# A change to a kernel

A Trainium2 kernel in raw Bass. Each change is traced through the code before it is run; then its result is given, and at the end why.

## The inputs

From the reference program:

~~~python
D_MODEL = 2048
BATCH = 1
SEQ = 256
DEPTH = 2
MIX_WIDTH = 2048
CONV_WIDTH = 1024
CONV_KERNEL = 31
MOBA_HEADS = 8
MOBA_HEAD_DIM = 128
MOBA_WIDTH = MOBA_HEADS * MOBA_HEAD_DIM
MOBA_BLOCK = 256
MOBA_TOPK = 3
MOBA_QCHUNK = 32
EVEN_IN = 3 * CONV_WIDTH + 4 * MOBA_WIDTH
DSA_HEADS = 16
DSA_HEAD_DIM = 128
DSA_WIDTH = DSA_HEADS * DSA_HEAD_DIM
Q_LORA = 512
KV_LORA = 256
IDX_HEADS = 16
IDX_DIM = 64
DSA_TOPK_MAX = 256
DSA_QCHUNK = 128
ODD_IN = Q_LORA + KV_LORA + IDX_DIM + IDX_HEADS + DSA_WIDTH
N_EVEN = (DEPTH + 1) // 2
N_ODD = DEPTH // 2
EPS = 1e-6
DEPTH_2 = 1
CHUNK = 64
GDN_HEAD_DIM = 128
GDN_WIDTH = D_MODEL // 2
GDN_HEADS = GDN_WIDTH // GDN_HEAD_DIM
SC_WIDTH = D_MODEL - GDN_WIDTH
GDN_CONV = 4
SC_CONV = 3
FFN_CONV = 3
N_MEM = 256
XATTN_HEADS = 4
XATTN_HEAD_DIM = D_MODEL // XATTN_HEADS
D_FF = ((8 * D_MODEL // 3 + 255) // 256) * 256
N_MIX_IN = 4 * GDN_WIDTH + 2 * GDN_HEADS + 3 * SC_WIDTH
_drawn_inputs = setup_inputs
def setup_inputs(seed=0):
    out = dict(first_inputs(seed))
    for name, value in second_inputs(seed + 1).items():
        if name != "x":
            out[name + "_2"] = value
    return out
def setup_inputs(seed=0):
    import zlib
    import numpy as np
    out = dict(_drawn_inputs(seed))
    spreads = {}
    factors = {'even_norm': 7.387,
     'even_b_glu': 8.0,
     'even_b_dw': 5.939,
     'even_conv_ln_g': 8.0,
     'even_conv_ln_b': 8.0,
     'even_b_pw': 6.928,
     'odd_norm': 4.069,
     'odd_q_norm': 5.566,
     'odd_kv_norm': 8.0,
     'odd_ik_ln_g': 5.506,
     'odd_ik_ln_b': 6.53,
     'mix_norm_2': 3.703,
     'gdn_out_norm_2': 34.821,
     'xattn_norm_2': 8.0,
     'mem_norm_2': 8.0,
     'ffn_norm_2': 21.149,
     'final_norm_2': 7.853}
    for name, (base, spread) in spreads.items():
        noise = np.random.default_rng([zlib.crc32(name.encode()), seed]).standard_normal(out[name].shape)
        drawn = base * np.exp(spread * noise) if base else spread * noise
        out[name] = jnp.asarray(drawn.astype(out[name].dtype))
    for name, factor in factors.items():
        out[name] = (out[name] * factor).astype(out[name].dtype)
    return out
~~~

## The kernel

This version passes the check below. Parts that the changes do not touch are left out, as marked.

~~~python
from contextlib import ExitStack, contextmanager
import numpy as np
import concourse.bass as bass
from concourse import mybir
F32 = mybir.dt.float32
F32R = mybir.dt.float32r
ACT = mybir.ActivationFunctionType
ALU = mybir.AluOpType
AX_X = mybir.AxisListType.X
P = 128
T = 256
TT = T // P
D = 2048
KT = D // P
EPS = 1e-6
NEG = -1.0e30
CW = 1024
CT = CW // P
TAPS = 31
HEADS = 8
# ... lines 21 to 28 left out
CHUNK = 64
N_MEM = 256
XH = 4
X_SCALE = (D // XH) ** -0.5
XT = D // XH // P
# ... lines 34 to 37 left out
WIDE = 4 * P
V_AHEAD = 7
NORMS = ("even_norm", "odd_norm", "mix_norm", "x_norm", "mem_norm", "ffn_norm")
# ... lines 41 to 43 left out
ACC = 2
STG = 4
PAD = 4
class Seg:
    def __init__(self, name, units, kt, staged=False, wide=False):
        self.name, self.units, self.kt, self.staged, self.wide = name, units, kt, staged, wide
        self.gated = name in ("e_gt", "e_bgate", "e_agate", "o_gate0", "o_gate1", "g_z")
        self.paired = staged or self.gated or name in ("e_k", "e_q", "o_iq", "o_q", "g_c", "x_q", "x_k")
        self.kq = kt // 4
        self.k0 = 8 if name in ("e_out", "g_out") else 0
        self.per_chunk = 2 if wide else max(2, 2 * KT // kt)
def segments():
    s = [Seg("e_gt", 8, 16), Seg("e_val", 8, 16, True), Seg("e_k", 8, 16),
         Seg("e_q", 8, 16), Seg("e_v", 8, 16, wide=True), Seg("e_bgate", 8, 16),
         Seg("e_agate", 8, 16), Seg("e_pw", 8, 8, True), Seg("e_out", 16, 16, wide=True),
         Seg("o_small", 8, 16), Seg("o_gate0", 8, 16), Seg("o_iq", 8, 4),
         Seg("o_gate1", 8, 16), Seg("o_q", 16, 4), Seg("o_out", 16, 16, wide=True),
         Seg("g_qkv", 24, 16, True), Seg("g_ab", 2, 16), Seg("g_z", 8, 16),
# ... lines 62 to 64 left out
    for p, (_, tiles) in enumerate(FFN_PARTS):
        s += [Seg(f"f_up{p}", 2 * tiles, 16, True), Seg(f"f_down{p}", 16, tiles, wide=True)]
    n = c = f = w = paired = gated = 0
    st = STG
    for g in s:
        g.n0, g.s0, g.c0, g.d0, g.f0, g.w0 = n, st, c, paired, f, w
# ... lines 71 to 73 left out
        g.g0 = gated
        gated += g.units if g.gated else 0
        paired += g.units if g.paired else 0
        st += g.units if g.staged else 0
# ... lines 78 to 80 left out
class Chain:
    def __init__(self, eng, sem):
        self.eng, self.sem, self.n, self.reg = eng, sem, 0, None
# ... lines 84 to 90 left out
    def loop(self, first, end, step):
        n0 = self.n
        with self.eng.Fori(first, end) as i:
# ... lines 94 to 98 left out
def param_rows(a):
# ... lines 100 to 111 left out
    dw = a["even_w_dw"].rearrange("a j (m p) -> (a j m) p", p=P)
    tables += [[("dw", dw[0:P])], [("dw_rest", dw[P:TAPS * CT])]]
    loads, cols = [], {}
    for t, table in enumerate(tables):
        r = 0
        for name, src in table:
# ... lines 118 to 123 left out
class Steps:
    def __init__(self):
        self.count, self.place, self.order = {}, {}, []
        add = self.add
# ... lines 128 to 138 left out
        both, first, second = (0, 1), (0,), (1,)
# ... lines 140 to 174 left out
    def of(self, eng, first=0):
        return [(name, key) for e, name, key in self.order if e == eng][first:]
def build(nc, a, out):
    S = segments()
    order = list(S.values())
    loads, COL, TABLES = param_rows(a)
    base = (nc.sbuf_base + 31) // 32 * 32
    at = [0]
# ... lines 183 to 188 left out
    KB = 1024
# ... lines 190 to 205 left out
    prm = place("prm", [P, TABLES * P])
# ... lines 207 to 209 left out
    eps = place("eps", [P, 1])
    rstd = place("rstd", [P, T])
    part = place("part", [P, 2, TT, 4])
    root = place("root", [P, 2, TT])
# ... lines 214 to 219 left out
    SCR = at[0]
    at[0] += 8 * KB + 256
    AR = at[0]
    xs = place("xs", [P, 2, TT, WIDE], off=SCR)
    rows = place("rows", [P, TABLES, P], off=AR + 8 * KB)
    sig = place("sig", [P, CT, T], off=AR)
    conv = place("conv", [P, CT, T], off=AR)
# ... lines 227 to 232 left out
    bg = place("bg", [P, HEADS, T], off=AR + 32 * KB)
# ... lines 234 to 271 left out
    for i, (name, k) in enumerate((("abt", TT * 16), ("beta", TT * GH), ("lg", TT * GH), ("at", TT * GH), ("sp", TT * GH),
                                   ("gcum", TT * GH), ("eg", TT * GH), ("dl", TT * GH), ("kf0", TT * GH),
                                   ("kf1", TT * GH), ("bg", TT * GH), ("tot", TT * 2 * GH), ("alog", GH), ("dtb", GH))):
# ... lines 275 to 281 left out
    for hh in range(2):
        tiles = {}
        for i, name in enumerate(tile_names):
# ... lines 285 to 293 left out
    memin = place("memin", [P, TT, D], off=AR)
    xv = place("xv", [P, TT, D], off=AR)
# ... lines 296 to 303 left out
    gain_out = place("gain_out", [P, D], off=H_OFF)
# ... lines 305 to 307 left out
    def p_slot(a_):
        return (a_ - A_ODD) % 3 if A_ODD <= a_ < A_X else a_ % 2
    def p_tile(a_):
# ... lines 311 to 321 stand in the diff
             "idx_ready", "relu_ready", "idx_added", "top_ready", "ql_ready", "ql_drained", "vd_ready", "vd_drained",
             "qkv_silu", "masks_ready", "state_zero", "gdn_pe", "gdn_act", "gdn_dve", "gdn_loaded",
             "mem_loaded", "mem_scaled", "ffn_silu", "ffn_prod", "act_ready",
             "act_chain", "dve_chain", "pool_chain"]
    sem = {n: nc.alloc_semaphore(n) for n in names}
# ... lines 327 to 338 left out
    seg_of_narrow = {g.f0 + j: (g, j) for g in order if not g.wide for j in range(g.units)}
    H_GROUPS = {"conv": 0, "qe": 2, "ya": 4, "cq": 6, "cq_again": 7, "gate": 8, "gdn": 12, "xattn": 16}
# ... lines 341 to 348 left out
    def emptied(g, units, add=0):
        return (sem["summed"], g.d0 + units + add) if g.paired else (sem["drained"], g.f0 + units + add)
    def gated_tile(g, jj):
        to, first = {"e_gt": (sig, 0), "e_bgate": (bg, 0), "e_agate": (ag, 0), "o_gate0": (gate, 0), "o_gate1": (gate, 8),
                     "g_z": (gz, 0)}[g.name]
        return flat(to[:, bass.ds(jj + first, 1), :])
    def wview(w, g, k0=0):
        return w.rearrange("(k p) n -> p k n", p=P)[:, k0:k0 + g.kt, :]
    def chunk_src(g, c, k):
        cols2 = g.per_chunk * P
        w1, w2 = a["even_w_in"][0], a["w_mix_in_2"][0]
        start = {"e_gt": (w1, CW), "e_val": (w1, 0), "e_q": (w1, 3 * CW), "e_k": (w1, 4 * CW),
                 "e_v": (w1, 5 * CW), "e_bgate": (w1, 6 * CW), "e_agate": (w1, 2 * CW),
                 "e_pw": (a["even_w_pw"][0], 0), "e_out": (a["even_w_out"][0], 0),
                 "o_gate0": (a["odd_w_in"][0], Q_LORA + KV_LORA + IDX_DIM + IDX_HEADS),
                 "o_gate1": (a["odd_w_in"][0], Q_LORA + KV_LORA + IDX_DIM + IDX_HEADS + 8 * P),
                 "o_iq": (a["odd_w_iq"][0], 0), "o_q": (a["odd_w_qb"][0], 0), "o_out": (a["odd_w_out"][0], 0),
                 "g_qkv": (w2, 0), "g_z": (w2, 3 * CW), "g_b": (w2, 4 * CW + 2 * GH),
                 "g_c": (w2, 5 * CW + 2 * GH), "g_h": (w2, 6 * CW + 2 * GH), "g_out": (a["w_mix_out_2"][0], 0),
                 "x_q": (a["w_xq_2"][0], 0), "x_k": (a["w_xk_2"][0], 0)}
        if g.name == "e_gt" and isinstance(k, int) and k == 0:
            return [(slice(u * P, (u + 1) * P), wview(w1, g)[:, :, CW + u * P:CW + (u + 1) * P]) for u in range(2)]
        if g.name in start:
            w, col = start[g.name]
            return [(slice(0, cols2), wview(w, g)[:, :, bass.ds(k * cols2 + col, cols2)])]
        if g.name == "o_small":
            v = wview(a["odd_w_in"][0], g)
            if k < 3:
                return [(slice(0, cols2), v[:, :, k * cols2:(k + 1) * cols2])]
            c0 = Q_LORA + KV_LORA
            return [(slice(0, 64), v[:, :, c0:c0 + 64]), (slice(64, 128), v[:, :, c0:c0 + 64]),
                    (slice(128, 144), v[:, :, c0 + 64:c0 + 80])]
        if g.name == "g_ab":
            return [(slice(u * P, u * P + GH), wview(w2, g)[:, :, 4 * CW + u * GH:4 * CW + (u + 1) * GH]) for u in range(2)]
        raise ValueError(g.name)
    def wide_src(g, i, b):
        where = {"e_v": (a["even_w_in"][0], 5 * CW, 0), "e_out": (a["even_w_out"][0], 0, 0), "o_out": (a["odd_w_out"][0], 0, 0),
                 "g_out": (a["w_mix_out_2"][0], 0, 0), "x_v": (a["w_xv_2"][0], 0, 0), "x_out": (a["w_xo_2"][0], 0, 0)}
        where |= {f"f_down{p}": (a["w_ffn_down_2"][0], 0, t0) for p, (t0, _) in enumerate(FFN_PARTS)}
# ... lines 388 to 393 left out
    steps = Steps()
    def after(eng, name, *key):
        e, n = steps.place[name, key]
# ... lines 397 to 403 stand in the diff
        t, r, name, src = row
        if name in ("ik_g", "ik_b"):
            for half in range(2):
                eng.dma_start(rows[r:r + 1, t, 64 * half:64 * half + 64], src).then_inc(sem[loaded_], 16)
        else:
            eng.dma_start(rows[r:r + src.shape[0], t, :], src).then_inc(sem[loaded_], 16)
    block = ctx.enter_context(nc.Block())
# ... lines 411 to 418 stand in the diff
                sp.wait_ge(sem["lo_ready"], g.n0 + 4 * i + 2 * b - 2)
            elif c >= RING:
                sp.wait_ge(sem["lo_ready"], ends[c - RING])
            slot = c % RING
            if g.wide:
                to = flat(ring[slot])[:, 0:2 * g.kq * WIDE].rearrange("p (k n) -> p k n", n=WIDE)
                sp.dma_start(to, wide_src(g, i, b)).then_inc(loaded[slot], 16)
                return
            if g.name.startswith("f_up"):
                srcs = [(slice(0, 2 * P), ffn_src(g, i, b))]
            else:
                srcs = chunk_src(g, c, 2 * i + b)
            for n, (cols, src) in enumerate(srcs):
                done = sem["first_loaded"] if g is order[0] and not looped and i == b == n == 0 else loaded[slot]
                sp.dma_start(chunk(slot, g)[:, :, cols], src).then_inc(done, 16)
        for g in order:
# ... lines 435 to 440 left out
            if g is order[0]:
                for row in other_tables:
                    load_rows(sp, row, "tables_loaded")
            if g.chunks > 2:
                with sp.Fori(1, g.chunks // 2) as i:
                    for b in range(2):
                        load(g, i, b, True)
        for c in range(4):
            cols = slice(c * WIDE, (c + 1) * WIDE)
            for t, scaler in enumerate(("dve", "act")):
                sp.wait_ge(sem["out_scaled_" + scaler], c + 1)
                sp.dma_start(out[0, t * P:(t + 1) * P, cols], x[:, t, cols]).then_inc(sem["stored"], 16)
        sp.wait_ge(sem["stored"], 8 * 16)
    @block.gpsimd
    def _(pool):
        ch = Chain(pool, sem["pool_chain"])
        pool.memset(ones[:], 1.0)
        pool.memset(eps[:], EPS)
        ch.link(pool.memset(ident[:], 0.0))
        ch.link(pool.affine_select(out=ident[:], in_=ident[:], compare_op=ALU.not_equal, fill=1.0, base=0,
                                   pattern=[[-1, P]], channel_multiplier=1))
# ... lines 462 to 468 stand in the diff
        for half in range(2):
            k = slice(8 * half, 8 * half + 8)
            pool.tensor_copy(whi[0][:, k, :], chunk(0, order[0])[:, k, 0:P]).then_inc(sem["first_hi"], 1)
        def load_uk(h):
            if h >= UKS:
                pool.wait_ge(sem["ql_ready"], h - UKS + 1)
            pool.dma_start(uk[:, h % UKS, :], a["odd_w_uk"][0, h]).then_inc(uk_loaded[h % UKS], 16)
        def load_uv(h):
# ... lines 477 to 482 stand in the diff
        for h in range(UKS):
            load_uk(h)
        for h in range(UVS, UVS + V_AHEAD):
# ... lines 486 to 491 left out
        pool.dma_start(gain1[:], a["final_norm"].unsqueeze(0).to_broadcast([P, D])).then_inc(sem["gain1_loaded"], 16)
        pool.wait_ge(sem["ht_ready"], 8 * 3)
        def select(m, cols, pattern, base_, mult, fill=0.0, op=ALU.is_ge):
            v = mat[m][:, cols]
# ... lines 496 to 499 left out
        first, second, both = slice(0, CHUNK), slice(CHUNK, P), slice(0, P)
# ... lines 501 to 506 left out
        select("block_sum", first, [[0, CHUNK]], CHUNK - 1, -1)
# ... lines 508 to 522 left out
        for p, (_, tiles) in enumerate(FFN_PARTS):
# ... lines 524 to 527 left out
            with ch.loop(0, tiles // 2, 1) as i:
                pool.wait_ge(sem["ffn_silu"], i + BODY0[p] + 1)
                pool.wait_ge(sem["posted"], 4 * i + up.s0 + 4)
# ... lines 531 to 539 left out
        pool.dma_start(gain_out[:], a["final_norm_2"].unsqueeze(0).to_broadcast([P, D])).then_inc(sem["gain_out_loaded"], 16)
# ... lines 541 to 562 left out
    def _(pe):
        mm = nc.tensor.matmul
        def unit(g, j, n, i=None, rhs=None, tiles_ready=None, norm=None, read=None):
            slot, m = n % WHL, width(g, j)
            k0 = n if i is None else n + WHL * i
            pe.wait_ge(*((sem["first_lo"], 1) if i is None and n == 0 else (sem["lo_ready"], k0 + 1)))
            if i is not None:
                pe.wait_ge(*emptied(g, n - g.n0 - ACC + 1, WHL * i))
            elif g.f0 + j >= ACC:
                before, at = seg_of_narrow[g.f0 + j - ACC]
                pe.wait_ge(*emptied(before, at + 1))
            cat = h_cat if rhs is None else rhs
            o = bank(g, n)
            for step in range(g.kt):
# ... lines 577 to 585 left out
                first, end = step == 0, step == g.kt - 1
# ... lines 587 to 598 left out
        def seg(name, tiles_ready=None, rhs=None, also=None, norm=None, read=None):
            g = S[name]
            straight = g.units % 4 != 0 or g.name == "o_small" or also
            for j in range(g.units if straight else 4):
                unit(g, j, g.n0 + j, None, rhs, tiles_ready if j == 0 else None, norm if j == 0 else None,
                     read if j == g.units - 1 else None)
                if also:
                    also(j)
            if not straight and g.units > 4:
                with pe.Fori(1, g.units // 4) as i:
                    for b in range(4):
                        unit(g, None, g.n0 + b, i, rhs)
        def wide_unit(g, j, cat, tiles_ready, act0, norm=None):
# ... lines 612 to 614 left out
            for t in range(TT):
# ... lines 616 to 618 left out
                for kk in range(g.kq):
# ... lines 620 to 626 left out
                    first, end = step == 0, step == g.kt - 1
# ... lines 628 to 664 left out
        def tables_beside(j):
            if j == 0:
                pe.wait_ge(sem["tables_loaded"], 16 * (len(other_tables) + 2))
                for t in range(1, TABLES):
                    ins = turn_rows(t, ps[PRM_BANK + t // 4][:, (t % 4) * P:(t % 4 + 1) * P])
                ins.then_inc(sem["tables_turned"], 1)
        pe.wait_ge(sem["consts_ready"], 1)
        pe.wait_ge(sem["gain_loaded"], 16)
        nc.tensor.transpose(ps[1][:, 0:GAIN], rows[0:GAIN, 0, :], ident[0:GAIN, 0:GAIN]).then_inc(sem["rows_turned"], 1)
        turn_first(0)
        pe.wait_ge(sem["params_loaded"], 16 * (len(first_table) - 1))
        turn_rows(0, ps[PRM_BANK]).then_inc(sem["rows_turned"], 1)
# ... lines 677 to 698 left out
        def e_heads_beside(u0):
            def also(j):
                u_ = u0 + j
                if u_ == 1:
                    pe.wait_ge(sem["quarter_clear"], 1)
                if 1 <= u_ <= HEADS:
                    h = u_ - 1
                    if h >= 2:
                        pe.wait_ge(sem["masked"], h - 1)
                    e_scores(h, ps[2 + h % 2]).then_inc(sem["scores_ready"], 1)
                if 3 <= u_ < 3 + HEADS:
                    turn_p(u_ - 3)
                if 4 <= u_ < 4 + HEADS:
                    h = u_ - 4
                    pe.wait_ge(sem["pt_ready"], h + 1)
                    if h >= 2:
                        pe.wait_ge(sem["o_drained"], h - 1)
                    e_values(h, h).then_inc(sem["o_ready"], 1)
                if u_ == 10:
                    pe.wait_ge(sem["conv_total"], 1)
                    pe.wait_ge(sem["masked"], HEADS - 1)
                    mm(ps[2][:, 0:T], ones[:], xsq[:], start=True, stop=True).then_inc(sem["conv_mean"], 1)
                if u_ == 12:
                    pe.wait_ge(sem["conv_total"], 2)
                    pe.wait_ge(sem["masked"], HEADS)
                    mm(ps[3][:, 0:T], ones[:], xsq[:], start=True, stop=True).then_inc(sem["conv_var"], 1)
            return also
# ... lines 726 to 761 left out
        seg("o_gate1", also=index_beside, read="tiles_read")
# ... lines 763 to 822 left out
        A, B, C = (lambda hh: ps[2 + hh]), (lambda hh: ps[4 + hh]), (lambda hh: ps[6 + hh])
# ... lines 824 to 905 left out
        def kv_turn(t, hh):
# ... lines 907 to 910 left out
            else:
                pe.wait_ge(sem["posted"], S["g_b"].s0 + 8)
# ... lines 913 to 1035 left out
        wide_seg("x_out", tiles_ready=H_GROUPS["xattn"], first=2)
        turn_first(5)
        for p in range(3):
            seg(f"f_up{p}", norm=5 if p == 0 else None)
            wide_seg(f"f_down{p}", cat=act_cat, act0=BODY0[p])
# ... lines 1041 to 1048 stand in the diff
            c = g.c0 + (n - g.n0) // g.per_chunk
            act.wait_ge(loaded[c % RING], 16 * loads_to[c] + (0 if i is None else 16 * i))
            if i is not None or n >= WHL:
                act.wait_ge(sem["acc_ready"], kn - WHL + 1)
# ... lines 1053 to 1059 left out
        def drain(g, n, i=None):
# ... lines 1061 to 1063 left out
            act.wait_ge(sem["acc_ready"], kn + 1)
            jj = j if i is None else j + 4 * i
            src = bank(g, n)[:, T:2 * T] if g.paired else bank(g, n)[:, 0:T]
# ... lines 1067 to 1073 stand in the diff
                act.wait_ge(sem["posted"], ks - STG + 1)
                ins = af(stage[:, s % STG, PAD:PAD + T], src, ACT.Copy)
            elif g.name in ("e_k", "e_q"):
                ins = af({"e_k": ke, "e_q": qe}[g.name][:, at_j, :].rearrange("p a t -> p (a t)"), src, ACT.Copy)
            elif g.name == "o_small":
                if j < QT:
                    ins = af(cq[:, j, :], src, ACT.Copy)
                elif j < QT + CKT:
                    ins = af(ckv[:, j - QT, :], src, ACT.Copy)
                elif j == 6:
                    ins = af(ik[:], src, ACT.Copy)
                else:
                    ins = af(iw[0:IDX_HEADS, :], src[0:IDX_HEADS], ACT.Copy, scale=(IDX_HEADS * IDX_DIM) ** -0.5)
            elif g.name == "x_q":
                if j >= 2 * XT:
                    act.wait_ge(sem["scores_ready"], A_X + j // XT - 1)
                ins = af(xq[:, j % (2 * XT):j % (2 * XT) + 1, :].rearrange("p a t -> p (a t)"), src, ACT.Copy)
            elif g.name == "x_k":
                ins = af(xk[:, at_j, :].rearrange("p a t -> p (a t)"), src, ACT.Copy)
            elif g.name == "g_c":
                ins = af(ysc[:, at_j, :].rearrange("p a t -> p (a t)"), src, ACT.Copy)
            elif g.name == "g_ab":
                ins = af(ab[j][0:GH, :], src[0:GH], ACT.Copy)
            elif g.name in ("o_iq", "o_q"):
                ins = af({"o_iq": iq, "o_q": qo}[g.name][:, at_j, :].rearrange("p a t -> p (a t)"), src, ACT.Copy)
            else:
                raise ValueError(g.name)
            ins.then_inc(sem["drained"], 1)
        def gate_function(g, j, i=None):
# ... lines 1103 to 1105 left out
            if g.name == "e_gt":
                ins = af(v, v, ACT.Sigmoid, bias=col("b_glu", CT + jj))
            else:
                ins = af(v, v, ACT.Silu)
            ins.then_inc(sem["gated"], 1)
        gates_done = {g.name: 0 for g in order if g.gated}
# ... lines 1112 to 1115 left out
        def col(name, j=0):
            return prm[:, bass.ds(j + COL[name], 1)]
        def split_to(n1):
            for n in range(st["split"], n1):
# ... lines 1120 to 1122 left out
        def drain_to(n1):
            for n in range(st["drained"], n1):
                drain(seg_of_unit[n][0], n)
            st["drained"] = max(st["drained"], n1)
        def late_silu(i):
            act.wait_ge(sem["posted"], S["g_qkv"].s0 + 4 * i + 4)
            v = qkv[:, bass.ds(4 * i, 4), :].rearrange("p a t -> p (a t)")
            af(v, v, ACT.Silu).then_inc(sem["qkv_silu"], 1)
        def seg(name, late=None, unrolled=False, tail=None):
            g = S[name]
            straight = g.units % 4 != 0 or g.name == "o_small" or unrolled or g.per_chunk > 2 or g.gated
            for j in range(g.units if straight else 4):
                split_to(g.n0 + j + 1)
                drain_to(g.n0 + j + 1 - LAG)
                if tail is not None and j < 4:
                    functions_to(tail, max(gates_done[tail], LAG + 2 + j))
                if g.gated and j > LAG:
                    functions_to(name, j - LAG)
                if late:
                    late(0, j)
            if not straight and g.units > 4:
                with act.Fori(1, g.units // 4) as i:
                    for b in range(4):
                        split(g, None, g.n0 + b, i)
                        drain(g, g.n0 + b - LAG, i)
                        if late:
                            late(i, b)
                st["split"], st["drained"] = g.n0 + g.units, g.n0 + g.units - LAG
# ... lines 1151 to 1163 left out
        def square(tile, which, t, c):
            if st["squared"] >= 2:
                act.wait_ge(sem["squared"], st["squared"] - 1)
            af(dump[:, st["squared"] % 2, :], tile, ACT.Square, accum_out=part[:, which, t, c:c + 1]).then_inc(sem["squared"], 1)
# ... lines 1168 to 1183 left out
        def table_for_roots():
            af(root[:, 0, :], root[:, 0, :], ACT.Sqrt)
        def deviation(count, which=0):
            act.wait_ge(sem["totalled"], count)
            af(root[:, which, :], root[:, which, :], ACT.Sqrt, bias=eps[:], scale=1.0 / D).then_inc(sem["std_ready"], 1)
        def scaled(k, source, c):
            if c >= 2:
                act.wait_ge(sem["turned"], 8 * norm_at[k] + 2 * c - 2)
            af(xs[:, c % 2, 1, :], source[:, 1, c * WIDE:(c + 1) * WIDE], ACT.Copy, scale=tok_rstd[:, 1:2])\
                .then_inc(sem["scaled_act"], 1)
        def hi(k, p):
            act.wait_ge(sem["turned"], 8 * norm_at[k] + p + 1)
            b = turned_tiles(k, p)
            for kk in range(2):
                ins = af(h_hi[:, 2 * b + kk, :], turn_bank(k, p)[:, kk * T:(kk + 1) * T], ACT.Copy,
                         scale=col(NORMS[k], 2 * b + kk))
            ins.then_inc(sem["ht_hi"], 1)
        def norm(k, source, roots, free):
# ... lines 1202 to 1204 left out
            for c in range(5):
                if c < 4:
                    scaled(k, source, c)
                if c >= 1:
                    if k == 0 and c == 1:
                        act.wait_ge(sem["params_ready"], 1)
# ... lines 1211 to 1214 left out
                    hi(k, 2 * c - 2), hi(k, 2 * c - 1)
        def h_round(group0, groups, source, ready, tile0=0):
            for q in range(groups):
# ... lines 1218 to 1232 stand in the diff
            seg(name, tail="e_gt" if name == "e_val" else None)
        wide_seg("e_v", v_drain)
        section("e_bgate", 3)
        v_drain(1)
        def exp_step(a_):
            act.wait_ge(sem["max_ready"], a_ + 1)
            for qt in range(TT):
                v, k = p_tile(a_)[:, qt, :], p_slot(a_)
                ins = af(v, v, ACT.Exp, bias=small[:, k, qt:qt + 1], accum_out=small[:, k, 2 + qt:3 + qt])
            ins.then_inc(sem["exp_done"], 1)
        def pt_step(a_, pt, src, used, h):
# ... lines 1244 to 1246 left out
            af(pt[:, a_ % 2].rearrange("p a t -> p (a t)"), src[:], ACT.Copy).then_inc(sem["pt_ready"], 1)
        def e_heads_beside(u0):
            def also(i, b):
                u_ = u0 + 4 * i + b
                if 4 <= u_ < 4 + HEADS:
                    exp_step(u_ - 4)
                if 6 <= u_ < 6 + HEADS:
                    h = u_ - 6
                    pt_step(h, pe_pt, ps[4 + h % 2], sem["o_ready"], h)
                if u_ == 14:
                    act.wait_ge(sem["conv_centred"], 1)
                    act.wait_ge(sem["o_ready"], HEADS)
                    af(csq[:], conv[:], ACT.Square).then_inc(sem["conv_sq"], 1)
                if u_ == 15:
                    act.wait_ge(sem["conv_var"], 1)
                    af(rstd[:], ps[3][:, 0:T], ACT.Sqrt, bias=eps[:], scale=1.0 / CW).then_inc(sem["conv_std"], 1)
            return also
        seg("e_bgate", e_heads_beside(0), unrolled=True)
        seg("e_agate", e_heads_beside(8), unrolled=True, tail="e_bgate")
        agate, pw, e_out = S["e_agate"], S["e_pw"], S["e_out"]
        split_to(pw.n0 + 1)
        drain_to(agate.n0 + 6)
        act.wait_ge(sem["conv_normed"], 1)
        for c in range(CT):
            af(conv[:, c, :], conv[:, c, :], ACT.Silu, bias=col("cln_b", c), scale=col("cln_g", c)).then_inc(sem["conv_silu"], 1)
        drain_to(agate.n0 + 7)
        functions_to("e_agate", 6)
        def conv_round(q):
            act.wait_ge(sem["agate_read"], q + 1)
            h_round(H_GROUPS["conv"] + q, 1, lambda _: conv[:, 4 * q:4 * q + 4],
                    lambda _: act.wait_ge(sem["conv_silu"], 4 * q + 4), 4 * q)
        def qe_round(q):
# ... lines 1279 to 1281 left out
            h_round(H_GROUPS["qe"] + q, 1, lambda _: qe[:, 4 * q:4 * q + 4], lambda _: None, CT + 4 * q)
        def ya_round(q):
            if q == 0:
                act.wait_ge(sem["acc_ready"], pw.n0 + 8)
            h_round(H_GROUPS["ya"] + q, 1, lambda _: ya[:, 4 * q:4 * q + 4],
                    lambda _: act.wait_ge(sem["posted"], pw.s0 + 4 * q + 4), 4 * q)
# ... lines 1288 to 1292 left out
        functions_to("e_agate", 8)
# ... lines 1294 to 1305 left out
        split_to(S["o_gate0"].n0 + 2)
        drain_to(S["o_gate0"].n0)
        af(osq[:, 0:QT], cq[:], ACT.Square)
        act.wait_ge(*emptied(S["o_small"], 8))
        af(osq[:, QT:QT + CKT], ckv[:], ACT.Square).then_inc(sem["cq_sq"], 1)
        def key_beside(i, b):
            if 4 * i + b == 2:
                act.wait_ge(sem["cq_stat"], 1)
                af(orq[:, 0, :], ps[2][:, 0:T], ACT.Sqrt, bias=eps[:], scale=1.0 / Q_LORA)
                af(orq[:, 1, :], ps[3][:, 0:T], ACT.Sqrt, bias=eps[:], scale=1.0 / KV_LORA).then_inc(sem["cq_std"], 1)
            if 4 * i + b == 4:
                act.wait_ge(sem["ik_var"], 1)
                af(rstd[:], ps[5][:, 0:T], ACT.Sqrt, bias=eps[:], scale=1.0 / IDX_DIM).then_inc(sem["ik_std"], 1)
# ... lines 1319 to 1384 left out
        A, B, C = (lambda hh: ps[2 + hh]), (lambda hh: ps[4 + hh]), (lambda hh: ps[6 + hh])
# ... lines 1386 to 1468 left out
        def ysc_round(q):
            af(h_hi[:, CT + 4 * q:CT + 4 * q + 4], ysc[:, 4 * q:4 * q + 4], ACT.Copy).then_inc(sem["hhi_ready"], 1)
# ... lines 1471 to 1485 left out
        for j in range(g.units):
# ... lines 1487 to 1494 left out
            if j == 6:
                act.wait_ge(sem["rstd_ready"], 5)
                af(memin[:, 1, :], memin[:, 1, :], ACT.Copy, scale=tok_rstd[:, 1:2]).then_inc(sem["mem_scaled"], 1)
# ... lines 1498 to 1555 left out
        for p in range(3):
            bodies = FFN_PARTS[p][1] // 2
            def gate_silu(i):
                act.wait_ge(sem["posted"], 4 * i + S[f"f_up{p}"].s0 + 2)
# ... lines 1560 to 1562 left out
                af(flat(fsg[:]), flat(cvg[:]), ACT.Silu).then_inc(sem["ffn_silu"], 1)
# ... lines 1564 to 1581 left out
        for c in range(4):
            act.wait_ge(sem["gained"], 8 + 2 * c + 2)
            v = x[:, 1, c * WIDE:(c + 1) * WIDE]
            af(v, v, ACT.Copy, scale=tok_rstd[:, 1:2]).then_inc(sem["out_scaled_act"], 1)
    @block.vector
    def _(dve):
        ch = Chain(dve, sem["dve_chain"])
        tt, stt = nc.vector.tensor_tensor, nc.vector.scalar_tensor_tensor
        st = {"split": 1, "posted": 0}
# ... lines 1591 to 1610 left out
        def conv_to(src, o, n_taps, weight):
            for tap in range(n_taps):
                win = src[:, PAD - n_taps + 1 + tap:PAD - n_taps + 1 + tap + T]
# ... lines 1614 to 1620 left out
        def post(g, n, i=None):
# ... lines 1622 to 1625 left out
            at_j = bass.ds(jj % (2 * XT) if g.name == "x_q" else jj, 1)
            dve.wait_ge(sem["drained"], g.f0 + jj + 1)
# ... lines 1628 to 1634 left out
            if g.name == "e_val":
                dve.wait_ge(sem["gated"], jj + 1)
# ... lines 1637 to 1648 left out
            elif g.name == "g_h":
                dve.wait_ge(sem["posted"], g.s0 + jj)
# ... lines 1651 to 1654 left out
            elif g.name == "e_pw":
                dve.wait_ge(sem["gated"], S["e_agate"].g0 + jj + 1)
# ... lines 1657 to 1659 left out
            ins.then_inc(sem["posted"], 1)
# ... lines 1661 to 1669 left out
        def seg(name, also=None, links=0, unrolled=False):
            g = S[name]
            straight = g.units % 4 != 0 or g.name == "o_small" or unrolled or g.per_chunk > 2
            for j in range(g.units if straight else 4):
                split_to(g.n0 + j + 1)
                post_to(g.n0 + j + 1 - LAG)
                if also:
                    also(j // 4, j % 4)
            if not straight and g.units > 4:
                with ch.loop(1, g.units // 4, links) as i:
                    for b in range(4):
                        split(g, None, g.n0 + b, i)
                        post(g, g.n0 + b - LAG, i)
                        if also:
                            also(i, b)
                st["split"], st["posted"] = g.n0 + g.units, g.n0 + g.units - LAG
# ... lines 1686 to 1696 left out
        def gain(table, c, squared, gained):
            for t in range(TT):
                dve.wait_ge(sem["squared"], squared + t + 1)
                cols = slice(c * WIDE, (c + 1) * WIDE)
                tt(x[:, t, cols], x[:, t, cols], table[:, cols], ALU.mult).then_inc(sem["gained"], 1)
# ... lines 1702 to 1708 left out
        def total(squared, which=0):
            dve.wait_ge(sem["squared"], squared)
            return nc.vector.tensor_reduce(root[:, which, :], part[:, which], AX_X, ALU.add)
        def inverse(count, rstd, which=0):
            dve.wait_ge(sem["std_ready"], count)
# ... lines 1714 to 1726 left out
        def first_rest(half):
            k = slice(8 * half, 8 * half + 8)
            dve.wait_ge(sem["first_hi"], half + 1)
            tt(wlo[0][:, k, :], chunk(0, order[0])[:, k, 0:P], whi[0][:, k, :].bitcast(F32), ALU.subtract)\
                .then_inc(sem["lo_ready" if half else "first_lo"], 1)
        def turned_rows(k, source):
# ... lines 1733 to 1739 left out
            if k == 0:
                dve.wait_ge(sem["rows_turned"], 2)
# ... lines 1742 to 1745 left out
        def norm(k, source, roots):
            total(SQUARES[k]).then_inc(sem["totalled"], 1)
# ... lines 1748 to 1750 left out
        def h_rest(group0, q, source, tile0=0):
            dve.wait_ge(sem["hhi_ready"], group0 + q + 1)
            t = slice(tile0 + 4 * q, tile0 + 4 * q + 4)
            tt(h_lo[:, t], source, h_hi[:, t].bitcast(F32),
               ALU.subtract).then_inc(sem["h_ready"], 1)
        dve.sem_inc(sem["posted"], STG)
        dve.sem_inc(sem["hi_ready"], 1)
        nc.vector.memset(stage[:], 0.0)
        def copy_params(tables):
            for t in tables:
                r0, r = (GAIN if t == 0 else 0), COL["rows", t]
                ins = nc.vector.tensor_copy(prm[:, t * P + r0:t * P + r], ps[PRM_BANK + t // 4][:, (t % 4) * P + r0:(t % 4) * P + r])
            ins.then_inc(sem["params_ready"], 1)
        def tables_beside(i, b):
            if 4 * i + b == 4:
                dve.wait_ge(sem["tables_turned"], 1)
# ... lines 1767 to 1773 stand in the diff
        dve.wait_ge(sem["rstd_ready"], 1)
        dve.wait_ge(sem["params_ready"], 1)
        turned_rows(0, x)
        seg("e_gt", tables_beside, unrolled=True)
# ... lines 1778 to 1785 stand in the diff
                    if tap == 0:
                        dve.wait_ge(sem["posted"], S["e_val"].s0 + c + 1)
                        ins = nc.vector.tensor_scalar(o, win, w, col("b_dw", c), ALU.mult, ALU.add)
                    else:
                        dve.wait_ge(sem["conv_tap"], n - 1)
# ... lines 1791 to 1800 stand in the diff
            post_to(g.n0 + j + 1 - LAG)
            e_v_taps(j // 4, j % 4)
        def mask_step(a_, bias, scale, bank_=None):
            dve.wait_ge(sem["scores_ready"], a_ + 1)
            if a_ >= 2:
                dve.wait_ge(sem["pt_turned"], a_ - 2 if A_ODD <= a_ < A_X else a_ - 1)
            src = (ps[2 + a_ % 2] if bank_ is None else bank_)[:]
            if bias is None:
                ins = nc.vector.tensor_scalar(flat(p_tile(a_)), src, scale, None, ALU.mult)
            else:
                ins = stt(flat(p_tile(a_)), src, scale, flat(bias[:]), ALU.mult, ALU.add)
# ... lines 1812 to 1817 left out
            k = p_slot(a_)
            ch.link(nc.vector.reciprocal(small[:, k, 4:6], small[:, k, 2:4]))
            tt(p_tile(a_), p_tile(a_), small[:, k, 4:6].unsqueeze(2).to_broadcast([P, TT, T]),
               ALU.mult).then_inc(sem["p_ready"], 1)
# ... lines 1822 to 1828 stand in the diff
                    dve.wait_ge(sem["emptied"], 4)
                    for bank_ in (2, 3):
                        ins = nc.vector.memset(ps[bank_][:, P:T], 0.0)
                    ins.then_inc(sem["quarter_clear"], 1)
# ... lines 1833 to 1839 stand in the diff
                if 5 <= u_ < 5 + HEADS:
                    scale_step(u_ - 5)
                if 7 <= u_ < 7 + HEADS:
                    h = u_ - 7
                    dve.wait_ge(sem["o_ready"], h + 1)
                    dve.wait_ge(sem["gated"], S["e_bgate"].g0 + h + 1)
                    tt(qe[:, h, :], ps[6 + h % 2][:, 0:T], bg[:, h, :], ALU.mult).then_inc(sem["o_drained"], 1)
                if u_ == 14:
                    dve.wait_ge(sem["conv_sq"], 1)
                    channel_sum(csq)
                if u_ == 13:
                    dve.wait_ge(sem["conv_mean"], 1)
                    ch.link(nc.vector.tensor_scalar(psq[:], ps[2][:, 0:T], 1.0 / CW, None, ALU.mult))
                    mean = psq[:].unsqueeze(1).to_broadcast([P, CT, T])
                    tt(conv[:], conv[:], mean, ALU.subtract).then_inc(sem["conv_centred"], 1)
                if u_ == 15:
                    dve.wait_ge(sem["conv_std"], 1)
                    ch.link(nc.vector.reciprocal(rstd[:], rstd[:]))
                    dve.wait_ge(sem["conv_centred"], 1)
                    tt(conv[:], conv[:], rstd[:].unsqueeze(1).to_broadcast([P, CT, T]), ALU.mult)\
                        .then_inc(sem["conv_normed"], 1)
            return also
        seg("e_bgate", e_heads_beside(0), unrolled=True)
        seg("e_agate", e_heads_beside(8), unrolled=True)
        pw, e_out = S["e_pw"], S["e_out"]
        split_to(pw.n0 + 1)
        post_to(S["e_agate"].n0 + 7)
        split_to(pw.n0 + 2)
        h_rest(H_GROUPS["conv"], 0, conv[:, 0:4])
        split_to(pw.n0 + 3)
        h_rest(H_GROUPS["conv"], 1, conv[:, 4:8])
        section("e_pw")
        seg("e_pw", lambda i, b: h_rest(H_GROUPS["qe"], 4 * i + b - 1, qe[:, 16 * i + 4 * b - 4:16 * i + 4 * b], CT)
# ... lines 1873 to 1883 left out
        def key_beside(i, b):
            if 4 * i + b == 2:
                dve.wait_ge(sem["cq_stat"], 1)
                dve.wait_ge(*emptied(S["o_small"], 8))
# ... lines 1888 to 1893 stand in the diff
                    ins = stt(ckv[:, t, :], ckv[:, t, :], col("kv_norm", t), orq[:, 1, :], ALU.mult, ALU.mult)
                ins.then_inc(sem["ckv_normed"], 1)
                for t in range(QT):
# ... lines 1897 to 1925 left out
        seg("o_gate0", key_beside, unrolled=True)
        seg("o_iq")
        seg("o_gate1", index_beside, unrolled=True)
# ... lines 1929 to 1950 left out
        dve.wait_ge(sem["gated"], S["o_gate1"].g0 + 8)
# ... lines 1952 to 1971 left out
        total(SQUARES[2]).then_inc(sem["totalled"], 1)
# ... lines 1973 to 1976 left out
        tt(root[:, 1, :], root[:, 1, :], tok_rstd1[:], ALU.mult).then_inc(sem["totalled"], 1)
# ... lines 1978 to 1982 left out
        A, B, C = (lambda hh: ps[2 + hh]), (lambda hh: ps[4 + hh]), (lambda hh: ps[6 + hh])
# ... lines 1984 to 2093 left out
        def o_gate(t):
            dve.wait_ge(sem["gated"], S["g_z"].g0 + 8)
            after(dve, "o_turn", t)
            for hh in range(2):
                v, cols = slice(4 * hh, 4 * hh + 4), slice(t * P, (t + 1) * P)
# ... lines 2099 to 2123 left out
        dve.wait_ge(sem["posted"], S["g_qkv"].s0 + 24)
# ... lines 2125 to 2152 left out
        for j in range(g.units):
# ... lines 2154 to 2156 left out
            if j == 5:
                total(SQUARES[4], 1).then_inc(sem["totalled"], 1)
# ... lines 2159 to 2167 left out
        total(SQUARES[3]).then_inc(sem["totalled"], 1)
# ... lines 2169 to 2233 left out
        total(SQUARES[6]).then_inc(sem["totalled"], 1)
# ... lines 2235 to 2261 left out
~~~

## The check

Each version is built for the chip and then run in the instruction-level simulator with its race detector on. The run must end, and the outputs must be finite and agree with the reference within bounds. A version can fail by a data race, a semaphore race, a deadlock, NaN or inf, wrong values, a read of memory that it has not written, or a refusal by the build. The simulator fills memory that was never written with NaN and refuses most reads of bytes that still belong to an earlier tile.

## Change 1, to the kernel above

~~~diff
--- before.py
+++ after.py
@@ -311,11 +311,11 @@
         return p_third[:] if p_slot(a_) == 2 else pe_p[:, p_slot(a_)]
     ps = [nc.alloc_psum_tensor(f"ps{i}", [P, 512], F32) for i in range(8)]
     acc = ps[0:ACC]
-    names = ["params_loaded", "tables_loaded", "tables_turned", "x_loaded0", "x_loaded1", "gain_loaded", "first_loaded", "first_hi", "first_lo", "consts_ready", "rows_turned", "params_ready",
+    names = ["params_loaded", "tables_loaded", "tables_turned", "x_loaded00", "x_loaded01", "x_loaded10", "x_loaded11", "gain_loaded", "first_loaded", "first_hi", "first_lo", "consts_ready", "rows_turned", "params_ready",
              "hi_ready", "lo_ready", "acc_ready", "drained", "summed", "gated", "posted",
              "row_ready", "emptied", "squared", "gained", "totalled", "std_ready", "rstd_ready", "scaled_dve", "scaled_act", "turned",
              "ht_hi", "ht_ready", "tiles_read", "agate_read", "hhi_ready", "h_ready", "x_normed", "gain1_loaded", "gain_out_loaded",
-             "conv_tap", "quarter_clear", "conv_total", "conv_mean", "conv_centred", "conv_sq", "conv_var", "conv_std", "conv_normed", "conv_silu",
+             "conv_tap", "pool_tap", "quarter_clear", "conv_total", "conv_mean", "conv_centred", "conv_sq", "conv_var", "conv_std", "conv_normed", "conv_silu",
              "scores_ready", "masked", "max_ready", "exp_done", "p_ready", "pt_turned", "pt_ready",
              "o_ready", "o_drained", "out_scaled_dve", "out_scaled_act", "stored",
              "cq_sq", "cq_stat", "cq_std", "cq_normed", "ik_sq", "ik_var", "ik_std", "ckv_normed", "iw_turned", "iw_ready",
@@ -397,7 +397,7 @@
         eng.wait_ge(sem["gdn_" + e], n)
     ctx = ExitStack()
     first_table = [row for row in loads if row[0] == 0]
-    HALF, GAIN = P // 2, D // P
+    GAIN = D // P
     assert COL["even_norm"] == 0 and first_table[0][2] == "even_norm"
     other_tables = [row for row in loads if row[0] != 0]
     def load_rows(eng, row, loaded_):
@@ -411,8 +411,9 @@
     UNITS = order[-1].n0 + order[-1].units
     @block.sync
     def _(sp):
-        for t in range(TT):
-            sp.dma_start(x[0:HALF, t, :], a["x"][0, t * P:t * P + HALF]).then_inc(sem[f"x_loaded{t}"], 16)
+        for h in range(2):
+            cols = slice(h * D // 2, (h + 1) * D // 2)
+            sp.dma_start(x[:, 0, cols], a["x"][0, 0:P, cols]).then_inc(sem[f"x_loaded0{h}"], 16)
         def load(g, i, b, looped):
             c = g.c0 + b if looped else g.c0 + 2 * i + b
             if looped:
@@ -462,7 +463,6 @@
         ch.link(pool.memset(causal[:], 0.0))
         pool.affine_select(out=causal[:], in_=causal[:], compare_op=ALU.is_ge, fill=NEG, base=0,
                            pattern=[[P, TT], [-1, T]], channel_multiplier=1).then_inc(sem["consts_ready"], 1)
-        load_rows(pool, first_table[0], "gain_loaded")
         for row in first_table[1:]:
             load_rows(pool, row, "params_loaded")
         pool.wait_ge(sem["first_loaded"], 16)
@@ -477,6 +477,18 @@
             if h >= UVS:
                 pool.wait_ge(sem["vd_ready"], h - UVS + 1)
             pool.dma_start(uv[:, h % UVS], a["odd_w_uv"][0, h].rearrange("(c p) d -> p c d", p=P)).then_inc(uv_loaded[h % UVS], 16)
+        pool.wait_ge(sem["params_ready"], 3)
+        for n in range(2 * TAPS):
+            c, tap = n % 2, n // 2
+            o, win = conv[:, c, :], u[:, c, tap:tap + T]
+            w = prm[:, c + COL["dw"] + tap * CT:c + COL["dw"] + tap * CT + 1]
+            if tap == 0:
+                pool.wait_ge(sem["posted"], S["e_val"].s0 + c + 1)
+                ins = pool.tensor_scalar(o, win, w, prm[:, c + COL["b_dw"]:c + COL["b_dw"] + 1], ALU.mult, ALU.add)
+            else:
+                pool.wait_ge(sem["pool_tap"], n - 1)
+                ins = pool.scalar_tensor_tensor(o, win, w, o, ALU.mult, ALU.add)
+            ins.then_inc(sem["pool_tap"], 1)
         pool.wait_ge(sem["acc_ready"], S["o_gate1"].n0 + 8)
         for h in range(UVS):
             load_uv(h)
@@ -1041,8 +1053,10 @@
     @block.scalar
     def _(act):
         af = nc.scalar.activation
-        for t in range(TT):
-            act.dma_start(x[HALF:P, t, :], a["x"][0, t * P + HALF:(t + 1) * P]).then_inc(sem[f"x_loaded{t}"], 16)
+        load_rows(act, first_table[0], "gain_loaded")
+        for h in range(2):
+            cols = slice(h * D // 2, (h + 1) * D // 2)
+            act.dma_start(x[:, 1, cols], a["x"][0, P:2 * P, cols]).then_inc(sem[f"x_loaded1{h}"], 16)
         st = {"split": 1, "drained": 0, "squared": 0}
         def split(g, j, n, i=None):
             slot, m, kn = n % WHL, width(g, j), (n if i is None else n + 4 * i)
@@ -1067,7 +1081,9 @@
             at_j = bass.ds(jj, 1)
             if g.gated:
                 if g.name == "e_bgate":
-                    act.wait_ge(sem["conv_tap"], 2 * TAPS * (j // 2 + 1))
+                    act.wait_ge(sem["pool_tap"], 2 * TAPS)
+                if j >= 2:
+                    act.wait_ge(sem["conv_tap"], 2 * TAPS * (j // 2))
                 ins = af(gated_tile(g, jj), src, ACT.Copy)
             elif g.staged:
                 s, ks = g.s0 + j, g.s0 + j + (0 if i is None else 4 * i)
@@ -1218,15 +1234,19 @@
                 ready(q)
                 af(h_hi[:, tile0 + 4 * q:tile0 + 4 * q + 4], source(q), ACT.Copy).then_inc(sem["hhi_ready"], 1)
         act.wait_ge(sem["consts_ready"], 1)
-        af(part[:, 1, 0, 0:1], eps[:], ACT.Sqrt)
+        af(root[:, 1, 0:1], eps[:], ACT.Sqrt)
+        for n, (h, t) in enumerate(((0, 0), (0, 1), (1, 0), (1, 1))):
+            act.wait_ge(sem[f"x_loaded{t}{h}"], 16)
+            if n >= 2:
+                act.wait_ge(sem["squared"], 2 * n - 2)
+            af(xs[:, n % 2].rearrange("p t n -> p (t n)"), x[:, t, h * D // 2:(h + 1) * D // 2], ACT.Square,
+               accum_out=part[:, 0, t, h:h + 1]).then_inc(sem["squared"], 2)
+        st["squared"] = 8
+        act.wait_ge(sem["totalled"], 1)
+        act.wait_ge(sem["squared"], 8)
         for t in range(TT):
-            act.wait_ge(sem[f"x_loaded{t}"], 32)
-            act.wait_ge(sem["squared"], 4 * t)
-            af(xs[:].rearrange("p a t n -> p (a t n)"), x[:, t, :], ACT.Square, accum_out=root[:, 0, t:t + 1])\
-                .then_inc(sem["squared"], 4)
-        st["squared"] = 8
-        act.wait_ge(sem["squared"], 8)
-        af(root[:, 0, :], root[:, 0, :], ACT.Sqrt, bias=eps[:], scale=1.0 / D).then_inc(sem["std_ready"], 1)
+            ins = af(root[:, 0, t:t + 1], part[:, 0, t, 1:2], ACT.Sqrt, bias=part[:, 1, t, 0:1], scale=1.0 / D)
+        ins.then_inc(sem["std_ready"], 1)
         norm(0, x, 1, None)
         act.wait_ge(sem["params_ready"], 2)
         for name in ("e_gt", "e_val", "e_k", "e_q"):
@@ -1767,7 +1787,9 @@
                 copy_params(range(1, TABLES))
                 dve.wait_ge(sem["params_ready"], 3)
                 ch.link(nc.vector.memset(u[:, :, 0:TAPS - 1], 0.0))
-        dve.sem_inc(sem["totalled"], 1)
+        dve.wait_ge(sem["squared"], 4)
+        nc.vector.tensor_scalar(part[:, 1, :, 0], part[:, 0, :, 0], 1.0 / D, EPS, ALU.mult, ALU.add)\
+            .then_inc(sem["totalled"], 1)
         dve.wait_ge(sem["rows_turned"], 1)
         nc.vector.tensor_copy(prm[:, 0:GAIN], ps[1][:, 0:GAIN]).then_inc(sem["params_ready"], 1)
         inverse(1, tok_rstd).then_inc(sem["rstd_ready"], 1)
@@ -1778,8 +1800,8 @@
         def conv_taps(first, per_unit, from_unit=0):
             def also(i, b):
                 at = 4 * i + b - from_unit
-                for n in range(first + at * per_unit, min(first + (at + 1) * per_unit, CT * TAPS)) if at >= 0 else ():
-                    two, tap = n // (2 * TAPS), n % (2 * TAPS) // 2
+                for n in range(first + at * per_unit, min(first + (at + 1) * per_unit, (CT - 2) * TAPS)) if at >= 0 else ():
+                    two, tap = n // (2 * TAPS) + 1, n % (2 * TAPS) // 2
                     c = 2 * two + n % 2
                     o, win = conv[:, c, :], u[:, c, tap:tap + T]
                     w = prm[:, c + COL["dw"] + tap * CT:c + COL["dw"] + tap * CT + 1]
@@ -1791,10 +1813,10 @@
                         ins = stt(o, win, w, o, ALU.mult, ALU.add)
                     ins.then_inc(sem["conv_tap"], 1)
             return also
-        seg("e_val", conv_taps(0, 7, 4), unrolled=True)
-        seg("e_k", conv_taps(28, 7), unrolled=True)
-        seg("e_q", conv_taps(84, 7), unrolled=True)
-        e_v_taps = conv_taps(140, 8)
+        seg("e_val", conv_taps(0, 6, 6), unrolled=True)
+        seg("e_k", conv_taps(12, 6), unrolled=True)
+        seg("e_q", conv_taps(60, 6), unrolled=True)
+        e_v_taps = conv_taps(108, 7)
         g = S["e_v"]
         for j in range(g.units):
             split_to(g.n0 + j + 1)
@@ -1822,7 +1844,7 @@
         def channel_sum(tiles):
             nc.vector.tensor_reduce(xsq[:], tiles[:].rearrange("p c t -> p t c"), AX_X, ALU.add).then_inc(sem["conv_total"], 1)
         def e_heads_beside(u0):
-            taps = conv_taps(204, 11)
+            taps = conv_taps(164, 6)
             def also(i, b):
                 u_ = u0 + 4 * i + b
                 if u_ == 0:
@@ -1833,7 +1855,8 @@
                 if u_ < 4:
                     taps(0, b)
                 if u_ == 9:
-                    dve.wait_ge(sem["conv_tap"], TAPS * CT)
+                    dve.wait_ge(sem["conv_tap"], TAPS * (CT - 2))
+                    dve.wait_ge(sem["pool_tap"], 2 * TAPS)
                     channel_sum(conv)
                 if 4 <= u_ < 4 + HEADS:
                     mask_step(u_ - 4, causal, MOBA_SCALE)
@@ -1888,6 +1911,7 @@
                 ch.link(nc.vector.tensor_scalar(ikt[:], ps[4][:, 0:T], 1.0 / IDX_DIM, None, ALU.mult))
                 ch.link(tt(ik[:], ik[:], ikt[:], ALU.subtract))
                 tt(ikt[:], ik[:], ik[:], ALU.mult).then_inc(sem["ik_sq"], 1)
+            if 4 * i + b == 3:
                 dve.wait_ge(sem["cq_std"], 1)
                 ch.link(nc.vector.reciprocal(orq[:], orq[:]))
                 for t in range(CKT):
~~~

### Trace

1. The diff in order.
 - Names: `x_loaded0/1` become four semaphores; `pool_tap` is added.
 - `HALF` goes.
 - SP loads x token tile 0 as two column halves, on `x_loaded00` and `x_loaded01`.
 - Pool drops the gain row load and gains a loop of 62 taps on `conv[:, 0:2]`, counted by `pool_tap`.
 - ACT takes the gain row load and x token tile 1.
 - ACT `drain` for gated segments: the `conv_tap` wait is rewritten.
 - ACT opening: four half squares into `part[:, 0]`, then two Sqrt into `root[:, 0]`.
 - DVE opening: `part[:, 1, :, 0]` computed, `totalled` +1.
 - DVE `conv_taps`: channels 2 to 7 only; starts become 0, 12, 60, 108, 164.
 - DVE `channel_sum` wait: `conv_tap` 186 and `pool_tap` 62.
 - DVE `key_beside`: the second half moves to step 3.

2. x loads. `x[:, 0, cols]` from rows 0:128 on SP and `x[:, 1, cols]` from rows 128:256 on ACT, with cols 0:1024 and 1024:2048. The four pieces cover x once. Each has its own semaphore, awaited at 16, so no increment of another DMA can satisfy a wait. This closes.

3. ACT squares. The order is (h,t) = (0,0),(0,1),(1,0),(1,1). `xs[:, n % 2]` holds TT*WIDE = 2*512 = 1024 elements, equal to D//2. Is the scratch reused too soon? n=2 waits `squared` 2 (n=0 finished) and n=3 waits 4 (n=1 finished), which orders both reuses. The total is 8, matching `st["squared"] = 8`.

4. DVE term. `dve.wait_ge(sem["squared"], 4)` follows n=0 and n=1, which wrote `part[:, 0, 0:2, 0]`. DVE writes sum/D + EPS to `part[:, 1, :, 0]` and posts `totalled` 1. ACT waits `totalled` 1 and `squared` 8, then computes sqrt(part1/D + bias), i.e. sqrt(total/D + EPS). The values are right, and the count of one `totalled` matches the removed `sem_inc`. The warm-up Sqrt now targets `root[:, 1, 0:1]`, apart from `part`.

5. Gain row. It is now a DMA from ACT on `gain_loaded`; PE still waits for 16 before turning `rows[0:GAIN, 0]`. The remaining rows of the first table stay on Pool, and PE waits 16*(len-1). The counts agree.

6. Pool taps. `pool.wait_ge(sem["params_ready"], 3)` orders the reads of `prm`. Tap 0 of c waits for `posted` at e_val.s0+c+1; DVE clears the padding of `u` through `ch.link` before that post. `conv` shares AR with `sig`, and the same post closes the read of `sig[:, c]`. Later taps wait `pool_tap` n-1, so tap n-2 on the same c is complete. Operands are SBUF, which Pool may use; `[P, 1]` scalars from `prm`. The Trainium skill does not say whether Pool runs this two-op form; nothing printed refuses it.

7. DVE tap numbering. `two = n // 62 + 1` gives channels 2,3 then 4,5 then 6,7. e_val units 6 and 7 cover 0..11, e_k 12..59, e_q 60..107, e_v 7 each 108..163, e_bgate 164..187 capped at 186. No gap. Unit 6 of e_val waits for the post of c=2 and c=3. With `post_to(g.n0 + j + 1 - LAG)` those posts precede unit 6 on DVE for any LAG up to 3; LAG's value is left out.

8. The gated drain now reads:
 `if g.name == "e_bgate": act.wait_ge(sem["pool_tap"], 2 * TAPS)` and, at the outer level, `if j >= 2: act.wait_ge(sem["conv_tap"], 2 * TAPS * (j // 2))`.
 The second test stands directly under `if g.gated:`, so it covers e_gt, e_bgate, e_agate, o_gate0, o_gate1 and g_z. For e_bgate: j=2 waits 62 (channels 2,3), j=7 waits 186, plus `pool_tap` 62; these match the pair order of the old wait.

9. What happens for e_gt, the first segment? `g.gated` makes ACT's `seg` straight, so `drain_to` calls `drain(seg_of_unit[n][0], n)` with no loop index. Units j=0 and j=1 pass. At j=2, ACT waits `conv_tap` >= 62*1 = 62. Is `conv_tap` above zero at that time? Its printed increment is in DVE's `conv_taps`, first used in `seg("e_val", conv_taps(0, 6, 6), unrolled=True)`, after `seg("e_gt", ...)`.

10. Can DVE get there while ACT stands still? Tap 0 of c=2 waits for `posted` at S["e_val"].s0 + 3. That needs `post` of e_val units, which wait `dve.wait_ge(sem["drained"], g.f0 + jj + 1)`, with e_val.f0 = 8 because e_gt has 8 narrow units. `drained` is incremented by ACT's `ins.then_inc(sem["drained"], 1)`, after the blocked wait in the same stream. It stays at 2, needs at least 9. The printed e_val post also waits `gated`, another ACT increment.

11. Could another engine release it? Pool's new taps increment `pool_tap`, not `conv_tap`, and themselves wait on e_val posts. PE fills at most ACC = 2 banks beyond what was emptied and stops. SP's ring stops too. The Trainium skill's sequencer description has an engine instruction wait on its semaphore, and ScalarE's queue is strict FIFO, so no later ACT drain can overtake the wait. The cycle is ACT on `conv_tap`, DVE on `drained`, `drained` on ACT.

12. Remaining places. `channel_sum` waits 186 and 62, which equal the counts produced. In `key_beside`, step 3 waits `cq_std`, produced at ACT's step 2; the `ckv` normalisation only moves one unit later and its following waits are semaphores. Neither is reached.

13. Weighing: the opening, the loads and the tap split close. The gated drain blocks on every schedule at e_gt unit 2, before any convolution, since the wait for channel taps is applied to a segment that precedes them. No race or wrong value is shown earlier. The forecast is a hang; a builder refusal of the Pool taps is the only unseen alternative.

Verdict before the run: it deadlocks (chance of passing: 3 in 100).

### Result

The version was refused by the build.

~~~text
ValueError: I-878: Engine Pool is invalid for TensorScalarPtr instruction. Must be DVE. A scalar_tensor_tensor runs only on the Vector engine (DVE), and the compiler refuses the program. Use nc.vector.scalar_tensor_tensor
  line 2283, in kernel: build(nc, args, out)
  line 455, in build: @block.gpsimd
  line 490, in _: ins = pool.scalar_tensor_tensor(o, win, w, o, ALU.mult, ALU.add)
~~~

## Trying a fix

The build refuses Engine Pool for `scalar_tensor_tensor`, kernel line 490. The change's Pool loop builds `tensor_scalar` for n = 0 and 1, where `tap` is 0; n = 2 gives tap 1 and reaches the refused call. Step 6 only left this form open. A repair must keep the 62 taps on Pool with separate multiply and add, a product buffer and waits between them. `rstd` is `[P, T]`; its printed users start at unit 15 of the head work, after `pool_tap` 62, so it likely lies idle and costs no space. Moving the taps to DVE would undo the offload. Steps 8 to 11 found a second fault: `if j >= 2` stands outside the `e_bgate` test, so e_gt waits for taps that come later. It is mended too.

~~~diff
--- before.py
+++ after.py
@@ -487,6 +487,7 @@
                 ins = pool.tensor_scalar(o, win, w, prm[:, c + COL["b_dw"]:c + COL["b_dw"] + 1], ALU.mult, ALU.add)
             else:
-                pool.wait_ge(sem["pool_tap"], n - 1)
-                ins = pool.scalar_tensor_tensor(o, win, w, o, ALU.mult, ALU.add)
+                pool.wait_ge(sem["pool_tap"], n)
+                ch.link(pool.tensor_scalar(rstd[:], win, w, None, ALU.mult))
+                ins = pool.tensor_tensor(o, o, rstd[:], ALU.add)
             ins.then_inc(sem["pool_tap"], 1)
         pool.wait_ge(sem["acc_ready"], S["o_gate1"].n0 + 8)
@@ -1083,6 +1084,6 @@
                 if g.name == "e_bgate":
                     act.wait_ge(sem["pool_tap"], 2 * TAPS)
-                if j >= 2:
-                    act.wait_ge(sem["conv_tap"], 2 * TAPS * (j // 2))
+                    if j >= 2:
+                        act.wait_ge(sem["conv_tap"], 2 * TAPS * (j // 2))
                 ins = af(gated_tile(g, jj), src, ACT.Copy)
             elif g.staged:
~~~

Waiting for `pool_tap` n completes the last add before `rstd` is overwritten, and `ch.link` likely completes the product before the add reads it. The total stays 62. With the `conv_tap` wait confined to e_bgate, e_gt can drain. Risks are a left-out use of `rstd`, a Pool refusal of the one-operation pointer form, although tap 0 got past its builder call, and left-out waits around the moved `key_beside` half. The other printed counts close, so a pass is more likely. Chance of passing: 82 in 100.

The patched version passed the check.

The run confirms that Pool's `tensor_scalar` with a pointer scalar and its `tensor_tensor` build, and that the outputs agree; the patched version was not run on a chip. The patch cures the fault. It gives up the fused form and, through one shared buffer, the overlap of the two channels. That `rstd` is idle and `ch.link` waits were guesses at left-out lines; the run raised nothing against them. No run tested the drain hunk alone.

## Why change 1 failed

The builder's rule, given by the message, decides the case: a `scalar_tensor_tensor` runs only on the Vector engine, wherever its operands lie. Before the change these taps stood in DVE's `conv_taps` as `stt`, which is `nc.vector.scalar_tensor_tensor`, so the engine protected them. The multiply and the add as two Pool instructions are accepted.

On a chip. The build refuses this version, so no program exists and nothing reaches a chip.

The trace in hindsight. The forecast of a hang in step 13 was wrong, and step 6 left the deciding question open. That step said "Operands are SBUF, which Pool may use" and that "nothing printed refuses it". Memory reach was checked, but not whether Pool has the instruction, and step 13 then set refusal aside as an unseen alternative. The printed code only hinted: the uses before the change go through `nc.vector.scalar_tensor_tensor`. Knowledge of the builder's engine rule would have decided it at the added line.

The second fault, in steps 8 to 11, is sound on the printed lines, but no run showed it, since the build stopped first. Its rule is that a wait shared by several segments must not ask one of them for a count that only a later segment produces, where that later segment itself needs work that the waiting engine has yet to do. The patched version puts the `conv_tap` wait under the `e_bgate` test and passed with both hunks in place.

Step 7's "any LAG up to 3" holds: unit 6 calls `post_to(g.n0 + 7 - LAG)`, which brings the e_val posts to 7 - LAG, and c = 3 needs four of them.

To carry over. When work is moved from the Vector engine to Pool, check for each instruction that the builder accepts it on that engine, before any semaphore count; SBUF operands alone do not make a `scalar_tensor_tensor` legal there.
